# A change to a kernel

A Trainium2 kernel in raw Bass. Each change is traced through the code before it is run; then its result is given, and at the end why.

## The inputs

From the reference program:

~~~python
D_MODEL = 1024
BATCH = 1
SEQ = 512
DEPTH = 1
CHUNK = 64
D_MIX = D_MODEL
D_POOL = D_MIX // 2
D_LRU = D_MIX - D_POOL
POOL_WINDOWS = (2, 4, 8, 16)
POOL_GROUPS = len(POOL_WINDOWS)
POOL_GW = D_POOL // POOL_GROUPS
LRU_HEADS = 8
LRU_HD = D_LRU // LRU_HEADS
CONV_W = 4
LRU_C = 8.0
PEER_HEADS = 8
PEER_NKEYS = 128
PEER_N = PEER_NKEYS * PEER_NKEYS
PEER_DKEY = 256
PEER_TOPK = 16
PEER_BLOCK = 128
LN_EPS = 1e-5
ALPHA = (2.0 * DEPTH) ** 0.25
BETA = (8.0 * DEPTH) ** -0.25
kernel_name = "hybrid_pool_rglru_peer_deepnorm_adaln"
_drawn_inputs = setup_inputs
def setup_inputs(seed: int = 0) -> dict:
    key = jax.random.key(seed)
    ks = jax.random.split(key, 32)
    f32 = jnp.float32
    D = D_MODEL
    L = DEPTH
    def nrm(k, shape, s):
        return jax.random.normal(k, shape, f32) * s
    gate_slots = jnp.repeat(jnp.array([0.0, 0.0, 1.0, 0.0, 0.0, 1.0], f32), D)
    a_c = jax.random.uniform(ks[15], (L, D_LRU), f32, 0.9, 0.999)
    a0 = a_c ** (1.0 / LRU_C)
    return {
        "x": nrm(ks[0], (BATCH, SEQ, D), 1.0),
        "c": nrm(ks[1], (BATCH, D), 1.0),
        "ln0_g": 1.0 + nrm(ks[2], (D,), 0.02),
        "ln0_b": nrm(ks[3], (D,), 0.02),
        "ada_w": nrm(ks[4], (L, D, 6 * D), 0.2 * D ** -0.5),
        "ada_b": gate_slots + nrm(ks[5], (L, 6 * D), 0.02),
        "w_in": nrm(ks[6], (L, D, D_POOL + 2 * D_LRU), D ** -0.5),
        "pool_w": nrm(ks[7], (L, POOL_GROUPS, POOL_GW, POOL_GW), POOL_GW ** -0.5),
        "pool_scale": 1.0 + nrm(ks[8], (L, D_POOL), 0.02),
        "conv_w": nrm(ks[9], (L, CONV_W, 1, D_LRU), CONV_W ** -0.5),
        "conv_b": nrm(ks[10], (L, D_LRU), 0.02),
        "lru_wa": nrm(ks[11], (L, LRU_HEADS, LRU_HD, LRU_HD), LRU_HD ** -0.5),
        "lru_ba": nrm(ks[12], (L, LRU_HEADS, LRU_HD), 0.02),
        "lru_wx": nrm(ks[13], (L, LRU_HEADS, LRU_HD, LRU_HD), LRU_HD ** -0.5),
        "lru_bx": nrm(ks[14], (L, LRU_HEADS, LRU_HD), 0.02),
        "lru_lambda": jnp.log(a0) - jnp.log1p(-a0),
        "w_out": nrm(ks[16], (L, D_MIX, D), BETA * D_MIX ** -0.5),
        "ln1_g": 1.0 + nrm(ks[17], (L, D), 0.02),
        "ln1_b": nrm(ks[18], (L, D), 0.02),
        "peer_wq": nrm(ks[19], (L, D, PEER_HEADS * PEER_DKEY), D ** -0.5),
        "peer_k1": nrm(ks[20], (L, PEER_NKEYS, PEER_DKEY // 2), (PEER_DKEY // 2) ** -0.5),
        "peer_k2": nrm(ks[21], (L, PEER_NKEYS, PEER_DKEY // 2), (PEER_DKEY // 2) ** -0.5),
        "peer_u": nrm(ks[22], (L, PEER_N, D), D ** -0.5),
        "peer_v": nrm(ks[23], (L, PEER_N, D), BETA),
        "ln2_g": 1.0 + nrm(ks[24], (L, D), 0.02),
        "ln2_b": nrm(ks[25], (L, D), 0.02),
    }
def setup_inputs(seed=0):
    import zlib
    import numpy as np
    out = dict(_drawn_inputs(seed))
    spreads = {}
    factors = {'lru_ba': 19.445, 'lru_bx': 5.725, 'ln2_g': 8.167, 'ln2_b': 8.021, 'pool_scale': 2.791}
    for name, (base, spread) in spreads.items():
        noise = np.random.default_rng([zlib.crc32(name.encode()), seed]).standard_normal(out[name].shape)
        drawn = base * np.exp(spread * noise) if base else spread * noise
        out[name] = __import__('jax').numpy.asarray(drawn.astype(out[name].dtype))
    for name, factor in factors.items():
        out[name] = (out[name] * factor).astype(out[name].dtype)
    return out
~~~

## The kernel

This version passes the check below. Parts that the changes do not touch are left out, as marked.

~~~python
from contextlib import ExitStack
import concourse.bass as bass
from concourse import mybir
from concourse.alu_op_type import AluOpType as ALU
F32 = mybir.dt.float32
F32R = mybir.dt.float32r
F16 = mybir.dt.float16
U32 = mybir.dt.uint32
I32 = mybir.dt.int32
ACT = mybir.ActivationFunctionType
AX = mybir.AxisListType
P = 128
D = 1024
KD = D // P
S = 512
TB = S // P
DENSE = TB - 1
SD = DENSE * P
XB = TB - 1
NMOD = 6
WINDOWS = (2, 4, 8, 16)
NG = len(WINDOWS)
CONV_W = 4
H = 8
DK = 256
NK = 128
K = 16
PICKS = H * K
CHUNK_C = 512
PIECES, SLOT_OF = zip(
    (("ada", 0), 0), (("ada", 1), 1), (("ada", 2), 2), (("ada", 3), 3),
    (("win", 1), 0), (("win", 0), 1), (("ada", 4), 2), (("ada", 5), 3), (("win", 2), 2), (("ada", 6), 3),
    (("wout", 0), 1), (("ada", 7), 3), (("wout", 1), 2), (("ada", 8), 0), (("ada", 9), 3),
    (("wq", 0), 0), (("wq", 1), 3), (("wq", 2), 1), (("wq", 3), 2))
BY_VECTOR = (6, 6, 6, 6)
NSPLIT = len(BY_VECTOR)
MOD_UPPER = 64
SPARE_N = 3 * P
SPARE_FIRST, SPARE_Z, SPARE_Q = 8, 2, 3
GATE_PIECES = (4, 5, 10, 11)
GATE_BANKS = {4: 6, 5: 5}
SLOTS = 4
CAND_A = 4 * K
CAND = CAND_A + (K - 4) * 4
LN_EPS = 1e-5
ALPHA = 2.0 ** 0.25
LRU_C = 8.0
DROPPED = -3.0e38
PAD_P = max(WINDOWS)
PAD_C = 4
NT = NK
GT = 2
RT = 2 * GT
OUTS = 2 * DENSE
NGROUP = NT // GT
PER = 4
LOOPS = NGROUP // PER - 1
CLOSE = 2
NBUF = 6
AT_GELU = 8
GATE_ROWS = 3
PICKS_AT = ((0, 0, 1, 1) + tuple(4 + c % 2 for c in range(PER, PER * AT_GELU))
            + tuple(4 + (c % 2 or c in (34, 46)) for c in range(PER * AT_GELU, PER * LOOPS)))
DH = D // 2
TOK = 2
PAIRS = 4
STEPS = DENSE * 2 * 4
BATCH = PAIRS * TOK
BUFS = 4
STAGE_T = 64
NST = SD // STAGE_T
T_TURN, T_RANK, T_SCATTER, T_STORE = 35, 36, STEPS, 4
T_EARLY = T_RANK + T_SCATTER + T_STORE
GATE_UP = 2.0 ** 15
COLS = {}
_n = 0
for _name, _w in (("c", 8), ("ada_b", 48), ("ln0_g", 8), ("ln0_b", 8), ("ln1_g", 8), ("ln1_b", 8),
                  ("pool_scale", 4), ("conv_b", 4), ("lru_ba", 4), ("lru_bx", 4), ("lam", 4),
                  ("conv_w", 16)):
    COLS[_name] = (_n, _n + _w)
    _n += _w
NCOLS = _n
ROWS = ("ln0_g", "ln0_b", "ln1_g", "ln1_b", "ln2_g", "ln2_b", "gate1_b", "gate2_b")
FIN_PARTS = ((slice(0, D),),) * (DENSE - 1) + ((slice(0, D // 2), slice(D // 2, D)),) + ((slice(0, D),),)
BANKS_X = (2, 3, 4, 5, 6)
Z_LEAD = 4
BANKS_R = (4, 5, 6, 2, 4, 5, 6, 4)
NZ = 12
Z_BANKS = 4
Y_BANKS = 7
AT_NATURAL = 1
X_STORE = 5
LAST_STORE = tuple(slice(a, a + NT // 8) for a in range(0, NT // 2, NT // 8))
assert sum(PICKS_AT[:PER * AT_GELU]) == PICKS and sum(PICKS_AT) == 2 * PICKS
BANKS_RANK = (7, 1)
BANKS_SCATTER = (7, 6)
AT_VAR = 12
AT_EXP = T_TURN - 2
AT_TURN = KD - 2
C_ID, C_IOTA, C_ONE, C_MEAN, C_EPS, C_CNT = 0, P, 2 * P, 3 * P, 3 * P + 1, 3 * P + 2
NCONST = C_CNT + NG * PAD_P
class Chain:
    def __init__(self, eng, sem, reg=None, per=0):
        self.eng, self.sem, self.reg, self.per, self.n = eng, sem, reg, per, 0
    def link(self, ins):
        ins.then_inc(self.sem, 1)
        self.n += 1
        self.eng.wait_ge(self.sem, self.n if self.reg is None else self.reg * self.per + self.n)
def build(nc, x, cols, rows, consts, ada_w, w_in, w_out, wq, pool_w, wa, wx, k1t, k2t, ut, u, v, out):
    ctx = ExitStack()
    with ctx:
        def sb(name, shape, dt=F32):
            return ctx.enter_context(nc.sbuf_tensor(name, shape, dt))
        def sem(name):
            return ctx.enter_context(nc.semaphore(name))
        gates = nc.dram_tensor("gates_dram", [NT // 2, P, NST, 2 * STAGE_T], F32, kind="Internal").ap()
        x_dram = nc.dram_tensor("x_between_dram", [TB, P, D], F32, kind="Internal").ap()
        early = nc.dram_tensor("early_dram", [T_EARLY, P, SD], F32, kind="Internal").ap()
        bank = [ctx.enter_context(nc.psum_tensor(f"bank{i}", [P, 512], F32)) for i in range(8)]
        row_g = sb("row_g", [P, D])
        row_b = sb("row_b", [P, D])
        row_gate = sb("row_gate", [P, D])
        cst = sb("cst", [P, NCONST])
        col = sb("col", [P, NCOLS])
        mod = sb("mod", [P, 48])
        sc = sb("sc", [P, 96])
        st = sb("st", [P, TB, 2, 6])
        mv = sb("mv", [P, TB, 2])
        sd = sb("sd", [P, TB])
        rstd = sb("rstd", [P, TB])
        nmean = sb("nmean", [P, TB])
        h_hi = sb("h_hi", [P, KD, S], F32R)
        pick_at = sb("pick_at", [P, PICKS], I32)
        pick_w, dots, pick_g = (sb(n, [P, PICKS]) for n in ("pick_w", "dots", "pick_g"))
        before = ExitStack()
        ARENA = 23552
        wbuf = before.enter_context(nc.sbuf_tensor("wbuf", [P, SLOTS * KD * CHUNK_C], F32))
        arena = before.enter_context(nc.sbuf_tensor("arena", [P, ARENA], F32))
        xt = before.enter_context(nc.sbuf_tensor("xt", [P, TB, D], F32))
        ramp = before.enter_context(nc.sbuf_tensor("ramp", [P, NG, PAD_P], F32))
        hsum, hmean = (before.enter_context(nc.sbuf_tensor(n, [P, H, KD], F32)) for n in ("hsum", "hmean"))
        before.close()
        u_raw = sb("u_raw", [P, RT, KD, P])
        v_raw = sb("v_raw", [P, RT, D])
        first_rows = sb("first_rows", [P, 2, D])
        gate_in = sb("gate_in", [P, 2, NST, 2, STAGE_T])
        sb("gap0", [P, 512])
        quad = sb("quad", [P, TB, D])
        v_hi, v_lo = (sb(n, [P, 2, 2, D], F32R) for n in ("v_hi", "v_lo"))
        w_hi = sb("w_hi", [P, 2, 2, SD], F32R)
        sb("gap1", [P, 768])
        w_lo = sb("w_lo", [P, 2, 2, S], F32R)
        sb("gap2", [P, 768])
        u_hi, u_lo = (sb(n, [P, GT, KD, P], F32R) for n in ("u_hi", "u_lo"))
        h_lo = sb("h_lo", [P, KD, S], F32R)
        sb("gap3", [P, 2048])
        h_nat = sb("h_nat", [P, D])
        picked = sb("picked", [P, D])
        w_raw = sb("w_raw", [P, 2 * GT, SD])
        GELU_AT = 21504
        gelu_out = arena[:, GELU_AT:GELU_AT + GT * SD].rearrange("p (g n) -> p g n", g=GT)
        ident = cst[:, C_ID:C_ID + P]
        iota = cst[:, C_IOTA:C_IOTA + P]
        ones = cst[:, C_ONE:C_ONE + P]
        mean_col = cst[:, C_MEAN:C_MEAN + 1]
        eps = cst[:, C_EPS:C_EPS + 1]
        inv_count = cst[:, C_CNT:C_CNT + NG * PAD_P].rearrange("p (g w) -> p g w", g=NG)
        def vec(name, j=None):
            a, b = COLS[name]
            return col[:, a:b] if j is None else col[:, a + j:a + j + 1]
        silu_c = sc[:, 0:8]
        scale1, bias1, scale2, bias2 = (sc[:, 8 * n:8 * n + 8] for n in (1, 2, 3, 4))
        decay = sc[:, 40:44]
        ndecay = sc[:, 44:48]
        t4 = [sc[:, 48 + 4 * n:52 + 4 * n] for n in range(7)]
        piece_buf = wbuf[:, :].rearrange("p (s k n) -> p s k n", s=SLOTS, k=KD)
        def carve(spec):
            at, got = 0, []
            for shape in spec:
                n = 1
                for w in shape:
                    n *= w
                a = arena[:, at:at + n]
                if len(shape) == 2:
                    a = a.rearrange("p (a b) -> p a b", a=shape[0])
                if len(shape) == 3:
                    a = a.rearrange("p (a b c) -> p a b c", a=shape[0], b=shape[1])
                got.append(a)
                at += n
            assert at <= ARENA, at
            return got
        AFTER_H = ARENA - 4 * CHUNK_C
        zg, zp, zx, pa, pb, xc, pw = carve(
            [(4, S), (NG, PAD_P + S), (4, PAD_C + S), (NG, PAD_P + S), (NG, PAD_P + S), (4, S), (NG, P)])
        _, wab, wxb = carve([(AFTER_H,), (4, P), (4, P)])
        gi, decayed = (wbuf[:, n * 4 * S:(n + 1) * 4 * S].rearrange("p (c n) -> p c n", c=4) for n in range(2))
        gr = zx[:, :, PAD_C:]
        y_pool, y_lru, y_gated = zp[:, :, PAD_P:], zg, pb[:, :, PAD_P:]
        h_full = pa[:, :, PAD_P:]
        third_q = w_lo.rearrange("p r s n -> p (r s n)").rearrange("p (w k n) -> p w k n", w=2, k=KD)
        third = v_hi.rearrange("p r s d -> p (r s d)")[:, 0:2 * D].rearrange("p (w k n) -> p w k n", w=2, k=KD)
        part = arena[:, ARENA - 2 * CHUNK_C:].rearrange("p (b n) -> p b n", b=2)
        (qT, sq, keys, e1, e2, wt, vs, s_all, s_val, s_pos, s_posf, cand, c_val, c_idx, dec, eq_a, eq_b,
         pk) = carve(
            [(2, 2, S), (2, 2, S), (2, NK), (TB, PICKS), (TB, PICKS), (TB, PICKS), (TB, PICKS),
             (3, TB, DK), (2, TB, K), (2, TB, K), (2, TB, K), (TB, CAND), (TB, K), (TB, K), (8, TB * K),
             (TB * K, K), (TB * K, K), (4, TB * H)])
        s_of = ([s_all[:, 0], s_all[:, 1], arena[:, ARENA - TB * DK:].rearrange("p (t n) -> p t n", t=TB), s_all[:, 2]]
                + [quad[:, n, :].rearrange("p (t n) -> p t n", t=TB) for n in range(TB)])
        stage_b, tail = carve([(NT, STAGE_T), (5120,)])
        stage = [wbuf[:, KD * CHUNK_C:3 * KD * CHUNK_C].rearrange("p (a b) -> p a b", a=NT), stage_b]
        key_words, hot_words = P * TOK // 2, 2 * PAIRS * P * TOK // 2
        key_of = tail[:, :key_words].bitcast(F16).rearrange("p (i t) -> p i t", t=TOK)
        hot_at = ([tail[:, key_words + n * hot_words:key_words + (n + 1) * hot_words] for n in range(BUFS)]
                  + [quad[:, n, :] for n in range(BUFS)])
        hot = [a.bitcast(F16).rearrange("p (n q i t) -> p n q i t", n=2, q=PAIRS, t=TOK) for a in hot_at]
        onehot = hot[:2] + hot[BUFS:BUFS + 2]
        gate = hot[2:BUFS] + hot[BUFS + 2:]
        wT = tail[:, key_words + BUFS * hot_words:key_words + BUFS * hot_words + S]
        iT, wThl = (arena[:, a:a + S].bitcast(F16).rearrange("p (b n t) -> p b n t", n=2, t=BATCH)
                    for a in (ARENA - 2 * S, ARENA - S))
        late_ada = tuple(a.rearrange("p t d -> p (t d)").rearrange("p (k n) -> p k n", k=KD) for a in (xt, quad))
        i1T, i2T, wTh, wTl = iT[:, :, 0], iT[:, :, 1], wThl[:, :, 0], wThl[:, :, 1]
        x_back = u_raw.rearrange("p t k e -> p t (k e)")
        x_last = first_rows[:, 0, :]
        def row_buf(n):
            return first_rows[:, n % NBUF, :] if n % NBUF < 2 else quad[:, n % NBUF - 2, :]
        def last_v(j):
            return tuple(t[:, 4 * j:4 * j + 4, :].rearrange("p (m k) n -> p m (k n)", m=2) for t in (h_hi, h_lo))
        def last_w(j):
            return tuple(t.rearrange("p g k e -> p (g k e)")[:, 2 * j * SD:2 * (j + 1) * SD]
                         .rearrange("p (m n) -> p m n", m=2) for t in (u_hi, u_lo))
        s_x = [sem(f"x_landed{n}") for n in range(TB)]
        s_piece = [sem(f"piece_landed{n}") for n in range(SLOTS)]
        s_u = [sem(f"u_landed{n}") for n in range(RT)]
        s_v = [sem(f"v_pair_landed{n}") for n in range(2)]
        s_g = [sem(f"gate_pair_landed{n}") for n in range(2)]
        s_early = [sem(f"early_landed{n}") for n in range(2)]
        s_spill = [sem(f"early_stored{n}") for n in range(GT)]
        s_cst, s_col, s_rows, s_gatew, s_keys, s_out = (
            sem(n) for n in ("cst_landed", "col_landed", "rows_landed", "gatew_landed", "keys_landed",
                             "out_stored"))
        s_stage = [sem(f"stage_stored{n}") for n in range(2)]
        s_last = [sem(f"last_gates_stored{n}") for n in range(len(LAST_STORE))]
        s_grow = sem("late_gate_block_summed")
        s_late = [sem(f"late_ada_landed{n}") for n in range(2)]
        s_tap = sem("last_tap_ready")
        (s_zero, s_silu, s_modmm, s_sc, s_aggr, s_sd, s_ln, s_tr, s_hfull_v, s_hfull_a, s_zmm, s_zev, s_poolmm, s_pooly,
         s_poolev, s_conv, s_gmm, s_sig, s_absl, s_expl, s_decay, s_a, s_th, s_bsq, s_sqrt,
         s_lru, s_part, s_gatein, s_rowg, s_ymm, s_yres, s_x0mul, s_x0) = (
            sem(n) for n in (
                "pads_zeroed", "silu_made", "mod_summed", "scales_ready", "stats_ready", "sd_ready",
                "normalised", "transposed", "h_full_by_vector", "h_full_by_scalar", "z_summed", "z_ready", "pool_summed", "pool_input_ready",
                "pool_ready", "conv_ready", "gate_summed", "gate_ready", "abs_lambda_ready", "exp_lambda_ready",
                "decay_ready", "a_ready", "tanh_ready", "b_square_ready", "b_root_ready",
                "lru_ready", "mod_part_ready", "gate_bias_landed", "gate_rows_ready", "y_summed", "y_read",
                "residual_scaled", "residual_ready"))
        (s_hmean, s_centre, s_qmm, s_qev, s_smm, s_sev, s_routed, s_e1e2, s_qsd,
         s_shift, s_exp, s_wt, s_hot, s_scmm, s_scev) = (
            sem(n) for n in (
                "head_mean_ready", "wq_centred", "q_summed", "q_ready", "scores_summed", "scores_ready",
                "scores_ranked", "experts_ready",
                "q_sd_ready", "values_shifted", "exp_ready", "weights_ready",
                "onehots_ready", "scatter_bank_full", "scatter_bank_read"))
        s_hhi, s_hlo, s_uhi, s_ulo, s_vhi, s_vlo, s_whi, s_wlo, s_keyof = (
            sem(n) for n in ("h_hi_ready", "h_lo_ready", "u_hi_ready", "u_lo_ready", "v_hi_ready", "v_lo_ready",
                             "weighted_hi_ready", "weighted_lo_ready", "key_table_ready"))
        s_amm, s_act, s_w, s_vmm, s_acc, s_zacc, s_fsd, s_frs = (
            sem(n) for n in ("expert_summed", "expert_gelu", "expert_weighted", "value_summed", "value_added",
                             "picked_zeroed", "final_sd_ready", "final_times_gain"))
        s_fin = [sem(f"output{n}_ready") for n in range(TB)]
        s_wthi, s_wtlo = sem("weights_hi_ready"), sem("weights_lo_ready")
        s_onehot = sem("index_onehots_ready")
        s_first = sem("first_weights_landed")
        s_ulo_part = sem("first_chunks_of_low_input")
        s_half = [sem(f"first_half_of_piece_{j}_landed") for j in range(NSPLIT)]
        s_vg = sem("last_values_gated")
        s_nmean, s_ln0 = sem("mean_times_rstd"), sem("first_normalised")
        s_xs, s_xb, s_xl = sem("residual_stored"), sem("residual_back"), sem("last_residual_back")
        s_rows_of = [sem(f"picked_rows_landed{n}") for n in range(NBUF)]
        s_pick, s_used, s_hnmm, s_hnat, s_dotg, s_pickg = (
            sem(n) for n in ("picks_ready", "picked_rows_used", "natural_h_summed", "natural_h_ready", "dots_gelu",
                             "picks_weighted"))
        s_evict = sem("closing_bank_read")
        s_cv, s_cl, s_cs, s_cg, s_cf, s_ff = (sem(n) for n in ("vector_step", "route_step", "softmax_step",
                                                         "late_gate_step", "final_step", "final_stats"))
        src = {"ada": ada_w, "win": w_in, "wout": w_out, "wq": wq}
        at_piece = {p: n for n, p in enumerate(PIECES)}
        win_order = [j for name, j in PIECES if name == "win"]
        def piece(name, j):
            return piece_buf[:, SLOT_OF[at_piece[(name, j)]]]
        def wait_piece(eng, name, j):
            n = at_piece[(name, j)]
            eng.wait_ge(s_piece[SLOT_OF[n]], 16 * SLOT_OF[:n + 1].count(SLOT_OF[n]))
        def used_up(n):
            name, j = PIECES[n]
            if name == "ada":
                return (s_modmm if j < NSPLIT else s_part), j + 1
            if name == "win":
                return s_wtlo, 4 * (win_order.index(j) + 1)
            if name == "wout":
                return s_ymm, 2 * TB
            return s_centre, 2 * (j + 1)
        def split_of(n):
            if n == 2:
                return third[:, 0], third[:, 1]
            if n == NZ + 2:
                return third_q[:, 0], third_q[:, 1]
            return u_hi[:, n % 2], u_lo[:, n % 2]
        def weights(n):
            if n < NZ:
                return piece("win", win_order[n // 4])[:, :, n % 4 * P:(n % 4 + 1) * P]
            h, half = divmod(n - NZ, 2)
            at = (h % 2) * DK + half * P
            return piece("wq", h // 2)[:, :, at:at + P]
        def of_batch(tables, n):
            return (tables[:, n:n + 1].rearrange("p b n (q t) -> p (b n) q t", q=PAIRS).unsqueeze(3)
                    .to_broadcast([P, 2, PAIRS, P, TOK]))
        block = ctx.enter_context(nc.Block())
        @block.sync
        def _(sp):
            for tb in range(TB):
                sp.dma_start(xt[:, tb, :], x[tb * P:(tb + 1) * P, :]).then_inc(s_x[tb], 16)
            for n, (name, j) in enumerate(PIECES):
                slot = SLOT_OF[n]
                if (name, j) == ("ada", 8):
                    sp.wait_ge(s_lru, 1)
                elif slot in SLOT_OF[:n]:
                    sp.wait_ge(*used_up(max(m for m in range(n) if SLOT_OF[m] == slot)))
                if name == "ada" and j < NSPLIT:
                    sp.dma_start(piece_buf[:, slot, 0:KD // 2], src[name][j][:, 0:KD // 2]).then_inc(s_half[j], 16)
                    sp.dma_start(piece_buf[:, slot, KD // 2:], src[name][j][:, KD // 2:]).then_inc(s_piece[slot], 16)
                    continue
                if (name, j) == ("win", win_order[0]):
                    sp.dma_start(piece_buf[:, slot, :, 0:2 * P], src[name][j][:, :, 0:2 * P]).then_inc(s_first, 16)
                    sp.dma_start(piece_buf[:, slot, :, 2 * P:], src[name][j][:, :, 2 * P:]).then_inc(s_piece[slot], 16)
                    continue
                sp.dma_start(piece_buf[:, slot], src[name][j]).then_inc(s_piece[slot], 16)
            def load_u(i, c):
                tile = i * RT + (c + RT)
                sp.wait_ge(s_ulo, i * RT + (c + 1))
                sp.dma_start(u_raw[:, c % RT:c % RT + 1], ut[bass.ds(tile, 1)]
                             .rearrange("a p k n -> p a k n")).then_inc(s_u[c % RT], 16)
            def store_early(i, c):
                tile = i * RT + c
                sp.wait_ge(s_act, i * RT + (c + 1))
                sp.dma_start(early[bass.ds(tile, 1)].rearrange("a p n -> p a n"),
                             gelu_out[:, c % GT:c % GT + 1, :]).then_inc(s_spill[c % GT], 16)
            sp.wait_ge(s_wtlo, NZ + 4)
            for s in range(RT):
                sp.dma_start(u_raw[:, s], ut[s]).then_inc(s_u[s], 16)
            with sp.Fori(0, X_STORE) as i:
                for s in range(RT):
# ... lines 354 to 363 left out
            def store_gates(i, b, pairs, done):
                sp.dma_start(gates[pairs, :, i * 2 + b:i * 2 + b + 1, :].rearrange("g p a n -> p g a n"),
                             stage[b].rearrange("p (g j a) t -> p g a (j t)", j=2, a=1)[:, pairs]
                             ).then_inc(done, 16)
            def store_last(n):
                store_gates(DENSE - 1, 1, LAST_STORE[n], s_last[n])
            def load_v(i, c):
                sp.dma_start(v_raw[:, c % 2 * 2:c % 2 * 2 + 2, :], v[bass.ds(i * 8 + 2 * c, 2)].rearrange("a p n -> p a n")
                             ).then_inc(s_v[c % 2], 16)
            def load_gates(i, c):
                sp.dma_start(gate_in[:, c % 2:c % 2 + 1].rearrange("p a b j t -> p a (b j t)"),
                             gates[bass.ds(i * PER + c, 1)].rearrange("a p b n -> p a (b n)")
                             ).then_inc(s_g[c % 2], 16)
            def load_early(i, c):
                sp.dma_start(w_raw[:, c % 2 * 2:c % 2 * 2 + 1, :], early[bass.ds(i * PER + c, 1)]
                             .rearrange("a p n -> p a n")).then_inc(s_early[c % 2], 16)
            def load_v(i, c):
                sp.dma_start(v_raw[:, c % 2 * 2:c % 2 * 2 + 2, :], v[bass.ds(i * 8 + 2 * c, 2)].rearrange("a p n -> p a n")
                             ).then_inc(s_v[c % 2], 16)
            def load_gates(i, c):
                sp.dma_start(gate_in[:, c % 2:c % 2 + 1].rearrange("p a b j t -> p a (b j t)"),
                             gates[bass.ds(i * PER + c, 1)].rearrange("a p b n -> p a (b n)")
                             ).then_inc(s_g[c % 2], 16)
            def load_early(i, c):
                sp.dma_start(w_raw[:, c % 2 * 2:c % 2 * 2 + 1, :], early[bass.ds(i * PER + c, 1)]
                             .rearrange("a p n -> p a n")).then_inc(s_early[c % 2], 16)
# ... lines 390 to 426 left out
            def load_pair(i, c, late=True):
                if late:
                    load_u(i, T_EARLY + c)
                sp.wait_ge(s_vlo, i * PER + (c + 1))
                load_v(i, c + 2)
                sp.wait_ge(s_w, i * PER + (c + 1))
                load_gates(i, c + 2)
                sp.wait_ge(s_wlo, i * PER + (c + 1))
                load_early(i, c + 2)
# ... lines 436 to 455 left out
            def load_rows(g, b, to=(row_g[:, :], row_b[:, :])):
                for row, name in zip(to, (g, b)):
                    r = ROWS.index(name)
                    pool.dma_start(row, rows[r:r + 1, :].to_broadcast([P, D])).then_inc(s_rows, 16)
            def load_gate_bias(name):
                r = ROWS.index(name)
                pool.dma_start(row_gate[:, :], rows[r:r + 1, :].to_broadcast([P, D])).then_inc(s_gatein, 16)
            for buf in (zp[:, :, 0:PAD_P], pa[:, :, 0:PAD_P], pb[:, :, 0:PAD_P], zx[:, :, 0:PAD_C], wab, wxb):
                pool.memset(buf, 0.0).then_inc(s_zero, 1)
            def affine(n):
                if n == 0:
                    pool.wait_ge(s_tr, 2 * KD)
                    pool.wait_ge(s_rows, 64)
                tb, cols_of = n // 2 % TB, slice(n % 2 * 512, n % 2 * 512 + 512)
                x_of = xt[:, tb, cols_of]
                if n < 2 * TB:
                    pool.tensor_tensor(x_of, x_of, row_g[:, cols_of], ALU.mult).then_inc(s_x0mul, 1)
                else:
                    pool.wait_ge(s_x0mul, n - 2 * TB + 1)
                    pool.tensor_tensor(x_of, x_of, row_b[:, cols_of], ALU.add).then_inc(s_x0, 1)
            def lo_weights(n):
                hi, lo = split_of(n)
                pool.wait_ge(s_wthi, n + 1)
                pool.tensor_tensor(lo, weights(n), hi.bitcast(F32), ALU.subtract).then_inc(s_wtlo, 1)
# ... lines 480 to 490 left out
            def centre(h):
                pool.wait_ge(s_hmean, h + 1)
                w = piece("wq", h // 2)[:, :, (h % 2) * DK:(h % 2 + 1) * DK]
                pool.tensor_tensor(w, w, hmean[:, h, :].unsqueeze(2).to_broadcast([P, KD, DK]), ALU.add
                                   ).then_inc(s_centre, 1)
# ... lines 496 to 511 left out
            def split_u(i, c):
                pool.wait_ge(s_uhi, i * RT + (c + 1))
                for ks, done in ((slice(0, KD // 2), s_ulo_part), (slice(KD // 2, KD), s_ulo)):
                    pool.tensor_tensor(u_lo[:, c % GT, ks], u_raw[:, c % RT, ks], u_hi[:, c % GT, ks].bitcast(F32),
                                       ALU.subtract).then_inc(done, 1)
# ... lines 517 to 531 left out
            def fetch(n):
                of, k = (u, v_rows)[n // PICKS], n % PICKS
                if n >= NBUF:
                    pool.wait_ge(s_used, n - NBUF + 1)
                pool.indirect_dma_start(row_buf(n), None, of, bass.IndirectOffsetOnAxis(ap=pick_at[:, k:k + 1], axis=0)
                                        ).then_inc(s_rows_of[n % NBUF], 16)
# ... lines 538 to 554 left out
            def root_of_variance(nth, tb):
                act.wait_ge(s_aggr, TB * nth + tb + 1)
                act.activation(sd[:, tb:tb + 1], mv[:, tb, 1:2], ACT.Sqrt, bias=eps).then_inc(s_sd, 1)
# ... lines 558 to 598 left out
            def evict(n):
                act.wait_ge(s_zmm, n + 1)
                dst = (zx[:, n % 4, PAD_C:], zp[:, n % 4, PAD_P:], zg[:, n % 4, :])[n // 4]
                act.activation(dst, bank[n % Z_BANKS][:, :], ACT.Gelu_apprx_tanh if n >= 8 else ACT.Copy
                               ).then_inc(s_zev, 1)
            def last_tap(c):
                act.activation(xc[:, c, :], bank[c][:, :], ACT.Identity, bias=vec("conv_b", c),
                               scale=vec("conv_w", 4 * (CONV_W - 1) + c)).then_inc(s_tap, 1)
# ... lines 607 to 645 left out
            def centre(h):
                act.wait_ge(s_hmean, h + 1)
                w = piece("wq", h // 2)[:, :, (h % 2) * DK:(h % 2 + 1) * DK]
                for k in range(KD):
                    last = act.activation(w[:, k, :], w[:, k, :], ACT.Identity, bias=hmean[:, h, k:k + 1])
                last.then_inc(s_centre, 1)
# ... lines 652 to 663 left out
            def queries(i, par, h, first):
                if not first:
                    act.wait_ge(s_smm, h - 1)
                for half in range(2):
                    act.wait_ge(s_qmm, h * 2 + (half + 1))
                    act.activation(qT[:, par, half, :], bank[half][:, :], ACT.Copy)
                    act.activation(sq[:, par, half, :], bank[half][:, :], ACT.Square).then_inc(s_qev, 1)
                    ahead = 2 * h + half + (3 if h == 0 else 2)
                    if ahead < 2 * H and (h != 1 or half):
                        hi_weights(NZ + ahead)
            def scores(h):
                act.wait_ge(s_smm, h + 1)
                if h == H // 2:
                    act.wait_ge(s_wtlo, NZ + H)
                for b in range(2):
                    act.activation(s_of[h][:, 2 * b:2 * b + 2, :],
                                   bank[(2, 5)[h % 2] + b][:, :].rearrange("p (t n) -> p t n", t=2), ACT.Copy
                                   ).then_inc(s_sev, 1)
            def hi_u(i, c):
                act.wait_ge(s_u[c % RT], i * 16 + 16 * (c // RT + 1))
                if c >= GT or not isinstance(i, int):
                    act.wait_ge(s_amm, i * RT + (c - (GT - 1)))
                act.activation(u_hi[:, c % GT], u_raw[:, c % RT], ACT.Copy).then_inc(s_uhi, 1)
            def early_gelu(i, c, banks):
                act.wait_ge(s_amm, i * RT + (c + 1))
                hi_u(i, c + GT)
                if c >= GT or not isinstance(i, int):
                    act.wait_ge(s_spill[c % GT], i * 32 + 16 * (c // GT))
                act.activation(gelu_out[:, c % GT, :], bank[banks[c % GT]][:, 0:SD], ACT.Gelu_apprx_tanh
                               ).then_inc(s_act, 1)
            def rank_tiles(a, b):
                for n in range(a, b):
                    early_gelu(0, n, BANKS_RANK)
# ... lines 697 to 736 left out
            def hi_v(i, c):
                act.wait_ge(s_v[c % 2], i * 32 + 16 * (c // 2 + 1))
                if c >= 2 or not isinstance(i, int) or i > 0:
                    act.wait_ge(s_vmm, i * PER + (c - 1))
                else:
                    act.wait_ge(s_last[c], 16)
                act.activation(v_hi[:, c % 2], v_raw[:, c % 2 * 2:c % 2 * 2 + 2, :], ACT.Copy).then_inc(s_vhi, 1)
            def late_gelu(i, c):
                act.wait_ge(s_amm, i * PER + (T_EARLY + c + 1))
                if c >= 2 or not isinstance(i, int) or i > 0:
                    act.wait_ge(s_wlo, i * PER + (c - 1))
                act.activation(w_raw[:, c % 2 * 2 + 1, :], bank[BANKS_SCATTER[c % 2]][:, 0:SD], ACT.Gelu_apprx_tanh
                               ).then_inc(s_act, 1)
            def hi_w(i, c):
                act.wait_ge(s_w, i * PER + (c + 1))
                if c >= 2 or not isinstance(i, int) or i > 0:
                    act.wait_ge(s_vmm, i * PER + (c - 1))
                act.activation(w_hi[:, c % 2], w_raw[:, c % 2 * 2:c % 2 * 2 + 2, :], ACT.Copy).then_inc(s_whi, 1)
            def prepare(i, c):
                hi_v(i, c + 1)
                late_gelu(i, c + 1)
                hi_u(i, T_EARLY + c + 3)
                hi_w(i, c + 1)
# ... lines 760 to 797 left out
            def modulation(j):
                pe.wait_ge(s_part, j + 1)
                if j in GATE_PIECES:
                    mm = pe.matmul(bank[GATE_BANKS[j]][:, :], ones, part[:, j % 2, :], start=True, stop=True)
                else:
                    at = 4 * j + (MOD_UPPER if j < NSPLIT else 0)
                    for m in range(4):
                        mm = pe.matmul(bank[7][:, at + m:at + m + 1], part[:, j % 2, m * P:(m + 1) * P],
                                       ones[:, 0:1], start=True, stop=True)
                mm.then_inc(s_modmm, 1)
            def spare(count, b):
                for _ in range(count):
                    pe.matmul(bank[b][:, 0:SPARE_N], ones, cst[:, 0:SPARE_N], start=True, stop=True)
            def upper_modulation(j):
                wait_piece(pe, "ada", j)
                for m in range(4):
                    for k in range(BY_VECTOR[j], KD):
                        pe.matmul(bank[7][:, 4 * j + m:4 * j + m + 1], piece("ada", j)[:, k, m * P:(m + 1) * P],
                                  silu_c[:, k:k + 1], start=(k == BY_VECTOR[j]), stop=(k == KD - 1))
            def transposes(stage_of, banks, chunks=range(KD)):
                base = KD * stage_of
                pe.wait_ge(s_ln if stage_of else s_ln0, TB)
                for k in chunks:
                    if stage_of and k == KD // 2:
                        pe.wait_ge(s_ln, TB + 1)
                    if k >= len(banks):
                        pe.wait_ge(s_hlo, base + k - len(banks) + 1)
                    for tb in range(TB):
                        mm = pe.transpose(bank[banks[k % len(banks)]][:, tb * P:(tb + 1) * P],
                                          xt[:, tb, k * P:(k + 1) * P], ident)
                    mm.then_inc(s_tr, 1)
            def thrice(out, k, n, pairs):
                (a_hi, a_lo), (b_hi, b_lo) = pairs
                pe.matmul(out, a_hi, b_lo, start=(k == 0), stop=False)
                pe.matmul(out, a_lo, b_hi, start=False, stop=False)
                return pe.matmul(out, a_hi, b_hi, start=False, stop=(k == n - 1))
# ... lines 834 to 846 left out
            def z_chunk(n, k):
                w_hi_of, w_lo_of = split_of(n)
                mm = thrice(bank[n % Z_BANKS][:, :], k, KD, ((w_hi_of[:, k, :], w_lo_of[:, k, :]),
                                                             (h_hi[:, k, :], h_lo[:, k, :])))
                if k == KD - 1:
                    mm.then_inc(s_zmm, 1)
# ... lines 853 to 864 left out
            def z_tiles(a, b):
                for n in range(a, b):
                    pe.wait_ge(s_wtlo, n + 1)
                    if n >= Z_BANKS:
                        pe.wait_ge(s_zev, n - Z_BANKS + 1)
                        pe.wait_ge(s_tap, min(n - Z_BANKS + 1, 4))
                    for k in range(KD):
                        z_chunk(n, k)
# ... lines 873 to 932 left out
            def query_chunk(h, half, k):
                w_hi_of, w_lo_of = split_of(NZ + 2 * h + half)
                return thrice(bank[half][:, :], k, KD, ((w_hi_of[:, k, :], w_lo_of[:, k, :]),
                                                        (h_hi[:, k, :], h_lo[:, k, :])))
# ... lines 937 to 945 left out
            def queries(h):
                for half in range(2):
                    pe.wait_ge(s_wtlo, NZ + 2 * h + half + 1)
                    pe.wait_ge(s_qev, h * 2 + (half - 1))
                    for k in range(KD):
                        mm = query_chunk(h, half, k)
                    mm.then_inc(s_qmm, 1)
# ... lines 953 to 966 left out
            def static_at(h):
                return lambda tb: slice(h * TB + tb, h * TB + tb + 1)
# ... lines 969 to 1013 left out
            def scatter(step):
                for q in range(4):
                    n, b = step * 2 + q // 2, (step * 2 + q // 2) % BUFS
                    pe.wait_ge(s_hot, n + 1)
                    pe.wait_ge(s_scev, step * 4 + q + 1)
                    for t in range(4):
                        pair, at = divmod(4 * (q % 2) + t, TOK)
                        pe.matmul(bank[q][:, t * P:(t + 1) * P], onehot[b][:, 1, pair, :, at],
                                  gate[b][:, 0, pair, :, at], start=True, stop=False)
                        mm = pe.matmul(bank[q][:, t * P:(t + 1) * P], onehot[b][:, 1, pair, :, at],
                                       gate[b][:, 1, pair, :, at], start=False, stop=True)
                    mm.then_inc(s_scmm, 1)
# ... lines 1026 to 1042 left out
            def late_gate_block(g):
                pe.wait_ge(s_part, 11 + g // 4)
                pe.wait_ge(s_act, T_EARLY + g + 3)
                pe.matmul(bank[BANKS_SCATTER[g % 2]][:, SD:], ones, part[:, g // 4, g % 4 * P:(g % 4 + 1) * P],
                          start=True, stop=True).then_inc(s_grow, 1)
            def values(w_of, v_of, t, half, first, last):
                (wh, wl), (vh, vl) = w_of, v_of
                t, d = slice(t * P, (t + 1) * P), slice(half * DH, (half + 1) * DH)
                o = 2 * (t.start // P) + half
                return thrice(bank[o][:, :], 0 if first else 1, 2 if last else 3, ((wh[:, t], wl[:, t]), (vh[:, d], vl[:, d])))
            def pair_of(q, j):
                return tuple(of[:, q, j, 0:SD] for of in (w_hi, w_lo)), tuple(of[:, q, j, :] for of in (v_hi, v_lo))
            def pair(i, c):
                expert_inputs(i, T_EARLY + c + 1, BANKS_SCATTER[(c + 1) % 2], i * RT + (T_EARLY + c))
                pe.wait_ge(s_wlo, i * PER + (c + 1))
                pe.wait_ge(s_vlo, i * PER + (c + 1))
                for t in range(DENSE):
                    for half in range(2):
                        for j in range(2):
                            w_of, v_of = pair_of(c % 2, j)
                            mm = values(w_of, v_of, t, half, isinstance(i, int) and i + c + j == 0, False)
                mm.then_inc(s_vmm, 1)
# ... lines 1065 to 1098 left out
            def block_stats(tb):
                for b in range(2):
                    last = ve.bn_stats(st[:, tb, b, :], xt[:, tb, b * 512:(b + 1) * 512])
                link(last)
                ve.bn_aggr(mv[:, tb, :], st[:, tb, :, :]).then_inc(s_aggr, 1)
            def mean_times_rstd(tb):
                ve.wait_ge(s_sd, tb + 1)
                link(ve.reciprocal(rstd[:, tb:tb + 1], sd[:, tb:tb + 1]))
                ve.wait_ge(s_aggr, tb + 1)
                ve.scalar_tensor_tensor(out=nmean[:, tb:tb + 1], in0=mv[:, tb, 0:1], scalar=-1.0,
                                        in1=rstd[:, tb:tb + 1], op0=ALU.mult, op1=ALU.mult).then_inc(s_nmean, 1)
            def normalise(nth, tb):
                ve.wait_ge(s_sd, TB * nth + tb + 1)
                link(ve.reciprocal(rstd[:, tb:tb + 1], sd[:, tb:tb + 1]))
                ve.wait_ge(s_aggr, TB * nth + tb + 1)
                ve.tensor_scalar(xt[:, tb, :], xt[:, tb, :], mv[:, tb, 0:1], rstd[:, tb:tb + 1],
                                 ALU.subtract, ALU.mult).then_inc(s_ln, 1)
# ... lines 1116 to 1141 left out
            def add_gate_row():
                ve.wait_ge(s_gatein, 16)
                for b in range(2):
                    j = GATE_PIECES[b]
                    ve.wait_ge(s_modmm, j + 1)
                    part_row = row_gate[:, b * 512:(b + 1) * 512]
                    ve.tensor_tensor(part_row, part_row, bank[GATE_BANKS[j]][:, :], ALU.add).then_inc(s_rowg, 1)
            def read_mod(a, b, pieces):
                ve.wait_ge(s_modmm, pieces)
                o = COLS["ada_b"][0]
                link(ve.tensor_tensor(mod[:, a:b], bank[7][:, a:b], col[:, o + a:o + b], ALU.add))
            def scales(shift, scale, g, b, out_scale, out_bias):
                ve.scalar_tensor_tensor(out=out_scale, in0=mod[:, scale:scale + 8], scalar=1.0, in1=vec(g),
                                        op0=ALU.add, op1=ALU.mult)
                link(ve.scalar_tensor_tensor(out=out_bias, in0=mod[:, scale:scale + 8], scalar=1.0, in1=vec(b),
                                             op0=ALU.add, op1=ALU.mult))
                ve.tensor_tensor(out_bias, out_bias, mod[:, shift:shift + 8], ALU.add).then_inc(s_sc, 1)
# ... lines 1159 to 1174 left out
            def low_weights_of(n):
                hi, lo = split_of(n)
                ve.wait_ge(s_wthi, n + 1)
                ve.tensor_tensor(lo, weights(n), hi.bitcast(F32), ALU.subtract).then_inc(s_wtlo, 1)
# ... lines 1179 to 1256 left out
            def window_sums(n):
                a, b, w = bufs[n], bufs[n + 1], WINDOWS[n]
                link(ve.tensor_tensor(b[:, n:, PAD_P:], a[:, n:, PAD_P:], a[:, n:, PAD_P - w // 2:PAD_P - w // 2 + S],
                                      ALU.add))
# ... lines 1261 to 1289 left out
            def affine(tb):
                if tb == 0:
                    ve.wait_ge(s_tr, KD)
                    ve.wait_ge(s_rows, 32)
                link(ve.tensor_tensor(xt[:, tb, :], xt[:, tb, :], row_g[:, :], ALU.mult))
                ve.tensor_tensor(xt[:, tb, :], xt[:, tb, :], row_b[:, :], ALU.add).then_inc(s_x0, 1)
            affine(0)
            affine(1)
            def head_mean(h):
                wait_piece(ve, "wq", h // 2)
                w = piece("wq", h // 2)[:, :, h % 2 * DK:(h % 2 + 1) * DK]
                link(ve.tensor_reduce(hsum[:, h, :], w, AX.X, ALU.add))
                ve.tensor_scalar(hmean[:, h, :], hsum[:, h, :], -1.0 / DK, None, ALU.mult).then_inc(s_hmean, 1)
            def last_residual(half):
                tb = TB - 1
                ve.wait_ge(s_x0, tb + 1)
                n = 2 * tb + half
                piece_x = xt[:, tb, half * 512:(half + 1) * 512]
                ve.wait_ge(s_ymm, n + 1)
                ve.tensor_tensor(y_gated[:, n % 4, :], bank[n % Y_BANKS][:, :],
                                 row_gate[:, half * 512:(half + 1) * 512], ALU.mult).then_inc(s_yres, 1)
                ve.wait_ge(s_yres, n + 1)
                link(ve.scalar_tensor_tensor(out=piece_x, in0=piece_x, scalar=ALPHA,
                                             in1=y_gated[:, n % 4, :], op0=ALU.mult, op1=ALU.add))
                link(ve.bn_stats(st[:, tb, half, :], piece_x))
            def last_normalise():
                tb = TB - 1
                ve.bn_aggr(mv[:, tb, :], st[:, tb, :, :]).then_inc(s_aggr, 1)
                ve.wait_ge(s_sd, TB + tb + 1)
                link(ve.reciprocal(rstd[:, tb:tb + 1], sd[:, tb:tb + 1]))
                ve.wait_ge(s_aggr, TB + tb + 1)
                for half in range(2):
                    piece_x = xt[:, tb, half * 512:(half + 1) * 512]
                    ve.tensor_scalar(piece_x, piece_x, mv[:, tb, 0:1], rstd[:, tb:tb + 1],
                                     ALU.subtract, ALU.mult).then_inc(s_ln, 1)
# ... lines 1325 to 1443 left out
            def split_u(i, c):
                ve.wait_ge(s_uhi, i * RT + (c + 1))
                ve.tensor_tensor(u_lo[:, c % GT], u_raw[:, c % RT], u_hi[:, c % GT].bitcast(F32), ALU.subtract
                                 ).then_inc(s_ulo, 1)
            def index_onehots(m):
                if m >= BUFS:
                    ve.wait_ge(s_scmm, 4 + 2 * (m - BUFS + 1))
                ve.tensor_tensor(onehot[m % BUFS], key_of.unsqueeze(1).unsqueeze(1).to_broadcast(both),
                                 of_batch(iT, m), ALU.is_equal).then_inc(s_onehot, 1)
            def gate_onehots(m):
                ve.wait_ge(s_onehot, m + 1)
                ve.tensor_tensor(gate[m % BUFS], onehot[m % BUFS][:, 0:1].to_broadcast(both),
                                 of_batch(wThl, m), ALU.mult).then_inc(s_hot, 1)
# ... lines 1457 to 1470 left out
            def weigh(c):
                ve.wait_ge(s_early[c % 2], 16 * (c // 2 + 1))
                ve.wait_ge(s_g[c % 2], 16 * (c // 2 + 1))
                ve.wait_ge(s_act, T_EARLY + c + 1)
                made = w_raw[:, c % 2 * 2:c % 2 * 2 + 2, :].rearrange("p j (b t) -> p j b t", b=NST)
                ve.tensor_tensor(made, made, gate_in[:, c % 2].rearrange("p b j t -> p j b t"), ALU.mult).then_inc(s_w, 1)
            def lo_v(c):
                ve.wait_ge(s_vhi, c + 1)
                if c < 2:
                    ve.wait_ge(s_last[2 + c], 16)
                ve.tensor_tensor(v_lo[:, c % 2], v_raw[:, c % 2 * 2:c % 2 * 2 + 2, :], v_hi[:, c % 2].bitcast(F32),
                                 ALU.subtract).then_inc(s_vlo, 1)
            def lo_w(c):
                ve.wait_ge(s_whi, c + 1)
                ve.tensor_tensor(w_lo[:, c % 2, :, 0:SD], w_raw[:, c % 2 * 2:c % 2 * 2 + 2, :], w_hi[:, c % 2].bitcast(F32),
                                 ALU.subtract).then_inc(s_wlo, 1)
# ... lines 1487 to 1505 left out
            def add_late_gate_block(g):
                part_row = row_gate[:, g * P:(g + 1) * P]
                ve.wait_ge(s_gatein, 32)
                ve.wait_ge(s_grow, g + 1)
                ve.tensor_tensor(part_row, part_row, bank[BANKS_SCATTER[g % 2]][:, SD:], ALU.add).then_inc(s_rowg, 1)
# ... lines 1511 to 1549 left out
            def gate_values(j):
                ve.wait_ge(s_v[j], 16 * (NGROUP // 2))
                ve.wait_ge(s_rowg, 10)
                pair_v = v_raw[:, 2 * j:2 * j + 2, :]
                ve.tensor_tensor(pair_v, pair_v, row_gate[:, :].unsqueeze(1).to_broadcast([P, 2, D]), ALU.mult
                                 ).then_inc(s_vg, 1)
# ... lines 1556 to 1563 left out
            def final_stats(x_of, tb, half):
                return ve.bn_stats(st[:, tb, half, :], x_of[:, halves[half]])
            def final_times_gain(x_of, tb, nth):
                ve.wait_ge(s_ff, nth + 1)
                ve.scalar_tensor_tensor(out=x_of, in0=x_of, scalar=mv[:, tb, 0:1], in1=row_g[:, :],
                                        op0=ALU.subtract, op1=ALU.mult).then_inc(s_frs, 1)
            def final_output(x_of, tb, nth):
                ve.wait_ge(s_fsd, nth + 1)
                link(ve.reciprocal(rstd[:, tb:tb + 1], sd[:, tb:tb + 1]))
                ve.wait_ge(s_frs, nth + 1)
                for part_of in FIN_PARTS[tb]:
                    ve.scalar_tensor_tensor(out=x_of[:, part_of], in0=x_of[:, part_of],
                                            scalar=rstd[:, tb:tb + 1], in1=row_b[:, part_of], op0=ALU.mult, op1=ALU.add
                                            ).then_inc(s_fin[tb], 1)
# ... lines 1578 to 1594 left out
            def evict(o):
                ve.wait_ge(s_vmm, PER * LOOPS + o + 1)
                ve.tensor_tensor(quad[:, o // 2, halves[o % 2]], bank[o][:, :], row_gate[:, halves[o % 2]], ALU.mult
                                 ).then_inc(s_evict, 1)
# ... lines 1599 to 1621 left out
def constants():
    import numpy as np
    a = np.zeros((P, NCONST), np.float32)
    a[:, C_ID:C_ID + P] = np.eye(P)
    a[:, C_IOTA:C_IOTA + P] = np.arange(P)
    a[:, C_ONE:C_ONE + P] = 1.0
    a[:, C_MEAN] = 1.0 / DK
    a[:, C_EPS] = LN_EPS
    for g, w in enumerate(WINDOWS):
        for t in range(PAD_P):
            a[:, C_CNT + g * PAD_P + t] = 1.0 / min(t + 1, w)
    return a
def kernel(x, c, ln0_g, ln0_b, ada_w, ada_b, w_in, pool_w, pool_scale, conv_w, conv_b,
# ... lines 1635 to 1639 left out
    def chunks(a):
        return np.asarray(a).reshape(-1, P).T
    def pieces(w):
        w = np.asarray(w).reshape(KD, P, -1, CHUNK_C)
        return np.ascontiguousarray(w.transpose(2, 1, 0, 3))
# ... lines 1645 to 1659 left out
    ins = {n: nc.dram_tensor(n + "_dram", a.shape, F32, kind="ExternalInput").ap() for n, a in arrays.items()}
    out = nc.dram_tensor("out_dram", (S, D), F32, kind="ExternalOutput").ap()
# ... lines 1662 to 1666 left out
~~~

## The check

Each version is built for the chip and then run in the instruction-level simulator with its race detector on. The run must end, and the outputs must be finite and agree with the reference within bounds. A version can fail by a data race, a semaphore race, a deadlock, NaN or inf, wrong values, a read of memory that it has not written, or a refusal by the build. The simulator fills memory that was never written with NaN and refuses most reads of bytes that still belong to an earlier tile. The race detector takes semaphore waits and drains, with what follows from them, as order. Queue order serves between TensorE's matmuls and transposes, except in the row-tile case below; on another engine it does not order a compute instruction's write after an earlier compute instruction's read, whatever the distance. It also counts as data races, when nothing orders them, two engines on one PSUM bank and 32-partition quadrant, reads included; two matmuls from different row tiles of one tiling mode into one bank and quadrant; and two Pool instructions in which different Q7 cores both read or both write the same 16 partitions, the cores being counted from each operand's start partition. A wait on an engine's compute instruction covers its earlier compute instructions. Most reads of SBUF or PSUM bytes last written under another tensor's name are refused, padding included.

## Change 1, to the kernel above

~~~diff
--- before.py
+++ after.py
@@ -129,6 +129,7 @@
         sd = sb("sd", [P, TB])
         rstd = sb("rstd", [P, TB])
         nmean = sb("nmean", [P, TB])
+        sb("line", [P, 8])
         h_hi = sb("h_hi", [P, KD, S], F32R)
         pick_at = sb("pick_at", [P, PICKS], I32)
         pick_w, dots, pick_g = (sb(n, [P, PICKS]) for n in ("pick_w", "dots", "pick_g"))
@@ -147,10 +148,11 @@
         sb("gap0", [P, 512])
         quad = sb("quad", [P, TB, D])
         v_hi, v_lo = (sb(n, [P, 2, 2, D], F32R) for n in ("v_hi", "v_lo"))
+        sb("half_row", [P, 64])
         w_hi = sb("w_hi", [P, 2, 2, SD], F32R)
-        sb("gap1", [P, 768])
+        sb("gap1", [P, 640])
         w_lo = sb("w_lo", [P, 2, 2, S], F32R)
-        sb("gap2", [P, 768])
+        sb("gap2", [P, 832])
         u_hi, u_lo = (sb(n, [P, GT, KD, P], F32R) for n in ("u_hi", "u_lo"))
         h_lo = sb("h_lo", [P, KD, S], F32R)
         sb("gap3", [P, 2048])
~~~

### Trace

1. The diff, hunk by hunk.
   - `sb("line", [P, 8])` before `h_hi`: 32 bytes per partition, never named again. Every later tensor moves up by 8 words together.
   - `sb("half_row", [P, 64])` between `v_lo` and `w_hi`: never named again. `w_hi` moves up 64 words relative to the arena.
   - `gap1` 768 to 640: `w_lo` moves by 64 - 128 = -64 words.
   - `gap2` 768 to 832: 64 + 640 + 832 = 1536 = 768 + 768, so `u_hi` and everything after keep their places.
   - No semaphore, bank, loop or instruction changes.

2. Does `line` break alignment or space? 32 bytes keeps fp32 operands aligned. Roughly 8.5k words precede `wbuf`, and the first set holds 16384 + 23552 + 4096 + 64 + 64 + 64 = 44224. That is about 52.7k words, near 210,820 bytes with `line`, against the about 208 KiB the Trainium skill's SBUF page calls usable. The addition fits, and both overlay sets shift alike.

3. Offsets from the start of `wbuf`. The arena is [16384, 39936). The second set runs: `u_raw` 0, `v_raw` 4096, `first_rows` 8192, `gate_in` 10240, `gap0` 11776, `quad` 12288, `v_hi` 16384, `v_lo` 20480, ending at 24576.
   - Before: `w_hi` [24576, 26112), `w_lo` [26880, 28928), `u_hi` 29696.
   - After: `w_hi` [24640, 26176), `w_lo` [26816, 28864), `u_hi` 29696.
   In arena words, `w_hi` is now [8256, 9792). `w_lo` goes from [10496, 12544) to [10432, 12480).

4. Does either move meet new bytes in the scatter carve? `stage_b` ends at 8192, `key_of` at 8320, and the hot buffers take 1024 each from 8320: hot 0 at 8320, hot 1 at 9344, hot 2 at 10368, hot 3 at 11392. `wT` starts at 12416. `w_hi` meets `key_of`, hot 0 and hot 1, plus no new buffer; `w_lo` meets hot 2, hot 3 and `wT`, as before. `hi_w` and `lo_w` come after `s_w` and `s_whi` in the late loop. Nothing new here.

5. The route carve: `c_idx` ends at 10432 and `dec` is [10432, 10944). `w_lo` formerly met `dec` from row 1 onward; it now also meets row 0 (64 words). `c_idx` is only touched at its end, not overlapped. The writes of `dec` are in left-out lines, so this place decides nothing.

6. The mixer carve: `zg` 0, `zp` 2048, `zx` 4160, `pa` 6224, `pb` [8336, 10448), `xc` [10448, 12496), `pw` 12496. Formerly `w_lo` began 48 words beyond `pb` and met only `xc` and 48 words of `pw`. Now [10432, 10448) is shared with `pb`. Row 3 of `pb` ends there, so these are `y_gated[:, 3, 496:512]`.

7. Is `w_lo` in use that early? `third_q` is all of `w_lo`, and `split_of` returns `third_q[:, 0], third_q[:, 1]` for `n == NZ + 2`, tile 14. The 16 shared words are the high half's k = 0, columns 0 to 15. In ACT's `queries`, h = 0 prepares `ahead` 3 and 4, and h = 1, half 0 is skipped. Tile 14 is therefore split before that loop, along with 12 and 13.

8. Is `y_gated` row 3 dead by then? `last_residual(1)` has n = 2*3 + 1 = 7, so it writes `y_gated[:, 3, :]` by VectorE, and reads it back after `s_yres`. Apart from the waits inside `link`, on VectorE's own steps, its waits are `s_x0`, `s_ymm` and `s_yres`; none concerns `s_wthi`, `s_wtlo` or `s_qmm`.

9. What holds ACT's tile-14 write back? Its weights come from `wq` piece 0, loaded after ada 8, whose load waits `s_lru`; that protects the old neighbour `xc`. Centring waits `s_hmean`, made by `head_mean`, which needs only the piece. Nothing in that printed chain waits for the residual or `s_yres` at 8. The bodies of `hi_weights` and `residual`, and ACT's order around them, are left out. A preceding second-norm square root for block 3 (wait `s_aggr` at 8) would order the write, but no printed line shows that placement.

10. How does it surface? ACT's write of `third_q[:, 0]` and VectorE's write and read of row 3 hit the same 16 words with no printed ordering: a data race. Should a VectorE low split precede the residual, the two writes could be ordered through `s_wthi`; PE would then read arena-written bytes as `w_lo`, a refused read.

11. Forecast: space, the restored `u_hi` placement and the scatter overlay hold. The 48 words of slack beyond `pb` are exceeded by 16, putting an early-split query tile on the residual's scratch. An unordered access is the likeliest first failure, ahead of the refused read; a pass would need an unseen ACT order.

Verdict before the run: it fails with a data race (chance of passing: 20 in 100).

### Result

The version failed with a data race.

~~~text
RaceCondition: Single-core race (core 0)
WRITE(arena) without proper synchronization with prior op READ(w_lo) which is Pool instruction #24, but this WRITE is only synchronized with Pool instructions through #10.
Prior Instruction I-614 :  PL TensorTensor wait:S[weights_hi_ready]>=15 out=[dt.float32r@w_lo_set+1024:[[2048, 128], [1, 1024]]] in=[dt.float32@wbuf_set+256:[[16384, 128], [512, 8], [1, 128]], dt.float32@w_lo_set:[[2048, 128], [1, 1024]]] op=AluOpType.subtract  update:S[weights_lo_ready]++1
Current Instruction I-8100 : DVE TensorTensor wait:S[y_summed]>=8 out=[dt.float32@arena_set+9936:[[23552, 128], [1, 512]]] in=[dt.float32@bank0_set:[[512, 128], [1, 512]], dt.float32@row_gate_set+512:[[1024, 128], [1, 512]]] op=AluOpType.mult  update:S[y_read]++1
~~~

## Trying a fix

Step 10 found the overlap. The message's pair is Pool #24, tile 14's subtraction reading `w_lo` from word 0, against VectorE's n = 7 write of arena [9936, 10448), ordered only through Pool #10. `gap1` at 640 starts `w_lo` at 10432; it needs its old 10496.

~~~diff
--- before.py
+++ after.py
@@ -151,7 +151,7 @@
         sb("half_row", [P, 64])
         w_hi = sb("w_hi", [P, 2, 2, SD], F32R)
-        sb("gap1", [P, 640])
+        sb("gap1", [P, 704])
         w_lo = sb("w_lo", [P, 2, 2, S], F32R)
-        sb("gap2", [P, 832])
+        sb("gap2", [P, 768])
         u_hi, u_lo = (sb(n, [P, GT, KD, P], F32R) for n in ("u_hi", "u_lo"))
         h_lo = sb("h_lo", [P, KD, S], F32R)
~~~

With 64 + 704 = 768, `w_lo` returns to arena words [10496, 12544), 48 beyond `pb`, and also off row 0 of `dec`. `gap2` at 768 keeps `u_hi` at 29696. `line`, `half_row` and the shifted `w_hi` remain. The remaining risk is `w_hi` at [8256, 9792), which meets the same scatter buffers and is written behind `s_w`; the space total is unchanged. A pass is expected. Chance of passing: 94 in 100.

The patched version passed the check.

The pass confirms that the two padding lines together suffice; neither was run alone, and the patched version was not run on a chip. The patch cures the overlap and adds no wait. It gives up the move of `w_lo` and the `gap2` change, but keeps `line`, `half_row` and the shift of `w_hi`. "it needs its old 10496" is too strong: any start from 10448 on clears `pb`. "Step 10 found the overlap" is also wrong: step 6 found the 16 shared words, and step 10 said how they would surface.

## Why change 1 failed

The check's rule decides: a wait or a drain must order a write after another engine's earlier read of the same bytes. Before the change no such order was needed, because 48 words lay between `pb` and `w_lo`; that spacing was the protection. A chip is exposed too: the Trainium skill's architecture page calls unsynchronised concurrent access to the same memory a real hazard, and residual values could replace tile 14's weights. Wrong values there were not run.

The trace in hindsight. Step 6's 16 words and steps 7 to 9 decide the case, and they hold. Step 10 named ACT's write against VectorE; the message instead names Pool's read of the same words, then VectorE's write. Steps 9 and 10 left open an order in the left-out `residual` and `hi_weights`; the result settles that no unseen order covers Pool's read. It also shows Pool, not VectorE, making tile 14's low half, so step 10's alternative cannot rest on a VectorE split of tile 14. The refused read of step 10 did not show in the failing version; in the patched version the overlap is gone.

To carry over. When padding between overlaid tensors changes, or a tensor is put among them, recompute each moved tensor's start and end in every carve of the shared arena, and compare the slack with the shift: here 48 words against 64. For any new shared words, check that waits or drains, with what follows from them, order each write against every other read and write of those words, here including the read by the engine that makes the low half.
